# A change to a kernel

A Trainium2 kernel in raw Bass. Each change is traced through the code before it is run; then its result is given, and at the end why.

## The inputs

From the reference program:

~~~python
D_MODEL = 1024
BATCH = 1
SEQ = 256
DEPTH = 2
DEC_BATCH = 8
DEC_SEQ = 4
PAST_LEN = 256
PAGE_SIZE = 128
N_A_LAYERS = DEPTH // 2
N_B_LAYERS = DEPTH - N_A_LAYERS
GDN_DK = 128
GDN_DV = 128
GDN_HEADS = D_MODEL // GDN_DK
GDN_QK = GDN_HEADS * GDN_DK
GDN_VW = GDN_HEADS * GDN_DV
GDN_CONV_CH = 2 * GDN_QK + GDN_VW
GDN_IN = GDN_CONV_CH + GDN_VW + 2 * GDN_HEADS
CONV_W = 4
GDN_CHUNK = 64
DIFF_HEADS = 8
DIFF_DH = D_MODEL // (2 * DIFF_HEADS)
ROPE_THETA = 10000.0
Q_BLOCK = 128
N_GROUPS = 4
EXP_PER_GROUP = 8
N_EXPERTS = N_GROUPS * EXP_PER_GROUP
D_FF_EXPERT = 512
TOP_K = 2
MOE_BLOCK = 128
EPS = 1e-6
kernel_name = 'yoco_gdn_diffattn_hmoe_step'
F32 = jnp.float32
~~~

The reference program's inputs, by name, type and shape:

~~~text
x_prompt: float32 [1, 256, 1024]
x_sample: float32 [8, 4, 1024]
state_delta: float32 [1, 8, 8, 128, 128]
state_conv: float32 [1, 8, 3, 3072]
cache_k: float32 [20, 128, 8, 128]
cache_v: float32 [20, 128, 8, 128]
page_table: int32 [8, 2]
norm_a: float32 [1, 1024]
w_in_a: float32 [1, 1024, 4112]
conv_w_a: float32 [1, 4, 3072]
a_log: float32 [1, 8]
dt_bias: float32 [1, 8]
onorm_a: float32 [1, 128]
w_out_a: float32 [1, 1024, 1024]
kv_norm: float32 [1024]
w_kv: float32 [1024, 2048]
norm_b: float32 [1, 1024]
w_q_b: float32 [1, 1024, 1024]
lam_b: float32 [1, 4, 64]
subln_b: float32 [1, 128]
w_out_b: float32 [1, 1024, 1024]
norm_m: float32 [2, 1024]
w_rg: float32 [2, 1024, 4]
b_rg: float32 [2, 4]
w_re: float32 [2, 1024, 32]
b_re: float32 [2, 32]
w_gate_e: float32 [2, 32, 1024, 512]
w_up_e: float32 [2, 32, 1024, 512]
w_down_e: float32 [2, 32, 512, 1024]
final_norm: float32 [1024]
~~~

## The kernel

This version passes the check below. Parts that the changes do not touch are left out, as marked.

~~~python
import math
from contextlib import ExitStack
import numpy as np
import concourse.bass as bass
from concourse import mybir
F32 = mybir.dt.float32
U32 = mybir.dt.uint32
I32 = mybir.dt.int32
ACT = mybir.ActivationFunctionType
ALU = mybir.AluOpType
AX = mybir.AxisListType
D_MODEL = 1024
# ... lines 13 to 20 left out
DK = 128
# ... lines 22 to 24 left out
DH = 64
N_GROUPS = 4
EXP_PER_GROUP = 8
N_EXPERTS = 32
D_FF_EXPERT = 512
# ... lines 30 to 44 left out
SLOT_COUNT = 10
# ... lines 46 to 96 left out
def gdn_phase(nc, m):
    ctx, sems = ExitStack(), []
    with ctx:
        def sb(name, shape, dt=F32):
            return ctx.enter_context(nc.sbuf_tensor(f"gdn_{name}", shape, dt))
# ... lines 102 to 104 left out
        NT, rows, H = TOK_TILES, TILE_ROWS, HEADS
        at = [slice(128 * t, 128 * t + rows[t]) for t in range(NT)]
        resid, ident, ones = m["resid"], m["ident"], m["ones"]
# ... lines 108 to 192 left out
        B = [ctx.enter_context(nc.psum_tensor(f"gdn_bank{i}", [128, 512], F32)) for i in range(8)]
# ... lines 194 to 229 left out
        def _(sp):
# ... lines 231 to 317 left out
        def _(pool):
# ... lines 319 to 322 left out
            def tails(p):
                if p:
                    pool.wait_ge(s["ends_T"], 2 * p)
                for a in range(2):
                    pool.wait_ge(s["proj_kept"], 12 * p + 6 * a + 6)
                    pool.wait_ge(s["rows_kept"], 2 * p + 2)
# ... lines 329 to 331 left out
            def decay(p, a):
# ... lines 333 to 336 left out
                P.tensor_tensor(Sn[:, a], Sd[:, a], eLast[:, 2:, 2 * p + a:2 * p + a + 1].broadcast_to([128, DEC_BATCH, DK]), ALU.mult).then_inc(s["Sn_decayed"], 1)
            def spread(p, a):
# ... lines 339 to 341 left out
                P.tensor_tensor(uB[:, a], u[:, a, 2, :].unsqueeze(1).broadcast_to([128, 2, DK]),
                                row_seq.unsqueeze(2).broadcast_to([128, 2, DK]), ALU.mult).then_inc(s["uB_made"], 1)
# ... lines 344 to 353 left out
        def _(act):
            A = nc.scalar
            act.wait_ge(s["squares"], 1)
            A.activation(sq[:, 0:1], small[:, 0:1], ACT.Sqrt).then_inc(s["warm"], 1)
# ... lines 358 to 365 left out
            A.activation(ss[:, :], ss[:, :], ACT.Sqrt, scale=1.0 / D_MODEL, bias=small[:, 0:1]).then_inc(s["roots"], 1)
# ... lines 367 to 389 left out
            def logs(p):
                for a in range(2):
                    for j in range(2):
                        act.wait_ge(s["sums2"], 4 * p + 2 * a + j + 1)
                        A.activation(rn[:, a, j, :], PB[j][:, 0:T_ALL], ACT.Ln, bias=small[:, 0:1]).then_inc(s["logs2"], 1)
            def head_logs(p):
                for a in range(2):
# ... lines 397 to 399 left out
                    A.activation(osum[:, a, :], YB[a][:, 0:T_ALL], ACT.Ln, scale=1.0 / DK, bias=small[:, 0:1]).then_inc(s["olog"], 1)
            def roots(p):
                act.wait_ge(s["logs2"], 4 * p + 4)
                for a in range(2):
                    A.activation(rn[:, a], rn[:, a], ACT.Exp, scale=-0.5).then_inc(s["roots2"], 1)
            def head_roots(p):
                act.wait_ge(s["olog"], 2 * p + 2)
                A.activation(osum[:], osum[:], ACT.Exp, scale=-0.5).then_inc(s["oroot"], 1)
# ... lines 408 to 418 left out
            def turned(p):
                for a in range(2):
# ... lines 421 to 424 left out
                    for t in range(2):
                        kt, vt = YB[a][:, 256 * t:256 * t + 128], YB[a][:, 256 * t + 128:256 * t + 256]
                        A.activation(vb[:, a, t, :], vt, ACT.Copy, scale=beta[:, t, h:h + 1]).then_inc(s["kv_kept"], 1)
                        A.activation(kg[:, a, t, :], kt, ACT.Copy, scale=beG[:, t, h:h + 1]).then_inc(s["kv_kept"], 1)
                        A.activation(kd[:, a, t, :], kt, ACT.Copy, scale=eL[:, t, h:h + 1]).then_inc(s["kv_kept"], 1)
                act.wait_ge(s["kv_T"], 3 * p + 3)
                for a in range(2):
                    h = 2 * p + a
                    kt, vt = CB[0][0:T_DEC, 256 * a:256 * a + 128], CB[0][0:T_DEC, 256 * a + 128:256 * a + 256]
                    for dst, src, by in ((vb, vt, beta), (kg, kt, beG), (kd, kt, eL)):
                        A.activation(dst[0:T_DEC, a, 2, :], src, ACT.Copy, scale=by[0:T_DEC, 2, h:h + 1]).then_inc(s["kv_kept"], 1)
# ... lines 436 to 507 left out
        def _(dve):
            V = nc.vector
            n_links = [0]
            def link(ins):
                n_links[0] += 1
                ins.then_inc(s["v"], 1)
                dve.wait_ge(s["v"], n_links[0])
# ... lines 515 to 530 left out
            for t in range(NT):
                r = rows[t]
                V.tensor_scalar(rdiag[0:r, at[t]], ident[0:r, 0:r], ss[0:r, t:t + 1], None, ALU.mult).then_inc(s["diag_made"], 1)
# ... lines 534 to 562 left out
            def conv_rows(p):
# ... lines 564 to 568 left out
                V.tensor_copy(cw[:], v[:, :, :, 24:28]).then_inc(s["rows_kept"], 1)
                for a in range(2):
                    ins = V.tensor_copy(cin[:, a, :, DEC0:].rearrange("p s (b c) -> p s b c", c=DEC_STRIDE)[:, :, :, 0:3],
                                        v[:, a, :, 0:24].rearrange("p s (b c) -> p s b c", c=3))
                    ins.then_inc(s["rows_kept"], 1) if a else None
            def conv(p, i):
                a, j = UNITS[i]
                dve.wait_ge(s["rows_kept"], 2 * p + 2)
# ... lines 577 to 607 left out
            def product(p, a):
# ... lines 609 to 619 left out
                V.tensor_tensor(TU[:, a, :, 1, :], ident[:, :].unsqueeze(1).broadcast_to([128, 2, 128]), M[:, 0, a], ALU.subtract).then_inc(s["lev_made"], 1)
            def dec_product(p):
# ... lines 622 to 630 left out
                V.tensor_tensor(TU2[:, :, 1, :], ident[0:T_DEC, 0:T_DEC].unsqueeze(1).broadcast_to([T_DEC, 2, T_DEC]), M2[:, :, 0, :], ALU.subtract).then_inc(s["lev_made"], 1)
# ... lines 632 to 644 left out
            def first_T(p, a):
# ... lines 646 to 769 left out
        def _(pe):
            T = nc.tensor
            def keep_busy(count):
                for _ in range(count):
                    T.matmul(CB[1][:, 0:128], idle[:, :], idle[:, :], start=True, stop=True)
# ... lines 775 to 815 left out
            def norm_sums(p):
                for a in range(2):
                    pe.wait_ge(s["squares2"], 2 * p + a + 1)
                    for j in range(2):
# ... lines 820 to 827 left out
                        T.matmul(PB[j][:, 0:T_ALL], ones[:, :], qk2[:, a, j, :], start=True, stop=True).then_inc(s["sums2"], 1)
# ... lines 829 to 847 left out
            def chain(p):
# ... lines 849 to 867 left out
                for a in range(2):
                    T.transpose(CB[0][0:T_DEC, 256 * a:256 * a + 128], kT[:, a, at[2]], ident[:, :])
                    last = T.transpose(CB[0][0:T_DEC, 256 * a + 128:256 * a + 256], qkv[:, a, 2, at[2]], ident[:, :])
# ... lines 871 to 875 left out
                for a in range(2):
                    pe.wait_ge(s["lev_made"], 3 * p + a + 1)
                    for t in range(2):
                        T.transpose(NB[a][:, 128 * t:128 * t + 128], TU[:, a, t, 1, :], ident[:, :])
                    if a == 0:
                        pe.wait_ge(s["lev_made"], 3 * p + 3)
                    T.transpose(NB[a][0:T_DEC, 256:288], TU2[:, a, 1, :], ident[0:T_DEC, 0:T_DEC]).then_inc(s["T1_made"], 1)
                for n in range(1, LEVELS):
# ... lines 884 to 898 left out
                    if n == 2:
                        pe.wait_ge(s["ends_copied"], 8 * p + 8)
                        if more:
                            pe.wait_ge(s["rows_kept"], 2 * q + 2)
                        for a in range(2):
                            T.matmul(NB[a][:, 384:512], rep[0:T_DEC, :], kd[0:T_DEC, a, 2, :], start=True, stop=True)
                            for j in range(3):
                                last = T.transpose(NB[a][0:27, 128 * j:128 * j + 128], ends[:, a, j, :], ident[:, :])
# ... lines 907 to 982 left out
                for a in range(2):
                    pe.wait_ge(s["o2_made"], 2 * p + a + 1)
                    T.matmul(YB[a][:, 0:T_ALL], ones[:, :], o2[:, a, :], start=True, stop=True).then_inc(s["osum_made"], 1)
# ... lines 986 to 1014 left out
            for t in range(NT):
                r = rows[t]
                T.matmul(NB[0][0:r, 128 + 8 * t:136 + 8 * t], upto[0:r, at[t]], g[0:r, t, :], start=True, stop=True)
                T.matmul(NB[0][0:r, 152 + 8 * t:160 + 8 * t], ones[:, :] if t < 2 else dec_same[0:r, :], g[0:r, t, :], start=True, stop=True)
            T.matmul(NB[0][:, 192:256], ones[0:T_DEC, :], decg[:, :, :].rearrange("p b h -> p (b h)"), start=True, stop=True).then_inc(s["sums_made"], 1)
            project(0, 5)
            pe.wait_ge(s["decays_in"], 1)
            for t in range(NT):
                r = rows[t]
                last = T.transpose(YB[0][0:2 * H, at[t]], gb[0:r, t].rearrange("p x h -> p (x h)"), ident[0:r, 0:r])
# ... lines 1025 to 1037 left out
            for _ in range(14):
                T.matmul(CB[1][:, 0:128], ident[:, :], ones[:, :], start=True, stop=True)
# ... lines 1040 to 1069 left out
def attn_phase(nc, m):
    ctx, sems = ExitStack(), []
    with ctx:
        def sb(name, shape, dt=F32):
            return ctx.enter_context(nc.sbuf_tensor(f"at_{name}", shape, dt))
# ... lines 1075 to 1077 left out
        NT, rows, H = TOK_TILES, TILE_ROWS, HEADS
        at = [slice(128 * t, 128 * t + rows[t]) for t in range(NT)]
        resid, ident, ones = m["resid"], m["ident"], m["ones"]
# ... lines 1081 to 1087 left out
        rot = sb("rot", [128, 512])
# ... lines 1089 to 1114 left out
        BB = [ctx.enter_context(nc.psum_tensor(f"at_pair{i}", [128, 2, 512], F32)) for i in range(2)]
        B = [BB[0][:, 0, :], BB[0][:, 1, :], BB[1][:, 0, :], BB[1][:, 1, :]]
        STEPS = DEC_BATCH // 2
        assert STEPS == H // 2
        B += [ctx.enter_context(nc.psum_tensor(f"at_bank{i}", [128, 512], F32)) for i in range(4, 8)]
        s = {n: sem(n) for n in (
            "squares roots inverse turns_made xT_made xT_kept lam_in lam_out kv_made kv_kept rotated q_rotated stored "
            "dT_made dT_kept QB_clear QB_made K0_in K1_in V_in KT_made KTd_kept KTa_kept S_made S_kept S_exp a_made aT_made aT_kept od_made od_kept "
            "rows_kept od_T od_sq od_sum od_root od_done qk_T qkT_kept sc_made sc_kept sc_exp pa_made paT_made paT_kept o_made o_kept on_sq on_root on_made onT_made onT_kept "
# ... lines 1124 to 1128 left out
        kbanks, vbanks, qbanks, few = (B[5], B[6]), (B[7], B[2]), (B[1], B[0]), B[3]
        turned_keys, S_bank, V_bank = (B[4], B[5]), B[6], B[7]
        out_banks = (B[5], B[7], B[6], B[0])
        block = ctx.enter_context(nc.Block())
        @block.sync
        def _(sp):
# ... lines 1135 to 1182 left out
        def _(pool):
# ... lines 1184 to 1186 left out
        def _(act):
# ... lines 1188 to 1193 left out
            A.activation(rstd[:, :], ss[:, :], ACT.Sqrt, scale=1.0 / D_MODEL, bias=m["eps"][:, 0:1]).then_inc(s["roots"], 1)
# ... lines 1195 to 1197 left out
            def v_kept(half, t, made):
                act.wait_ge(s["kv_made"], made)
                src = vbanks[t] if t < 2 else few
                A.activation(v_t[0:rows[t], t, 512 * half:512 * half + 512], src[0:rows[t], :], ACT.Copy, scale=rstd[0:rows[t], t:t + 1]).then_inc(s["kv_kept"], 1)
# ... lines 1202 to 1206 left out
            A.copy(qTd[:, :, :], B[4][:, 0:256].rearrange("p (h r) -> p h r", h=H)).then_inc(s["dT_kept"], 1)
            for b in range(2):
                A.copy(XK[:, b, :, PAST_LEN:], B[4][:, 256:512].rearrange("p (h r) -> p h r", h=H)).then_inc(s["dT_kept"], 1)
# ... lines 1210 to 1216 left out
            def sample_exp(pair):
                act.wait_ge(s["S_kept"], pair + 1)
                A.activation(P[:, :], P[:, :], ACT.Exp, bias=mx[:, 1:2], scale=DH ** -0.5, accum_out=sm[:, 0:1]).then_inc(s["S_exp"], 1)
# ... lines 1220 to 1223 left out
            def head_exp(i, u):
                act.wait_ge(s["sc_kept"], 2 * i + u + 1)
                for t in range(2):
                    for c in range(2):
                        lo = SCORES * c + 128 * t
                        n = 128 * (t + 1)
                        A.activation(Pu[:, u, lo:lo + n], Pu[:, u, lo:lo + n], ACT.Exp, bias=mxu[:, u, 2 * t + c:2 * t + c + 1],
                                     scale=DH ** -0.5, accum_out=smu[:, u, 2 * t + c:2 * t + c + 1]).then_inc(s["sc_exp"], 1)
# ... lines 1232 to 1248 left out
            for i in range(STEPS):
# ... lines 1250 to 1256 left out
                    keys_kept(i + 1, 0, 3)
                    for u in range(2):
                        turned(i + 1, u)
                for u in range(2):
                    weights_kept(i, u)
# ... lines 1262 to 1271 stand in the diff
                for j in range(2):
                    act.wait_ge(s["onT_made"], 2 * t + j + 1)
                    A.activation(oT[:, 4 * j:4 * j + 4, at[t]], B[2 * t + j][:, :].rearrange("p (h r) -> p h r", h=4), ACT.Copy, scale=subln[:, 0:1]).then_inc(s["onT_kept"], 1)
        @block.vector
        def _(dve):
            V = nc.vector
            st = {"n": 0}
            def link(ins):
                st["n"] += 1
                ins.then_inc(s["v"], 1)
                dve.wait_ge(s["v"], st["n"])
            V.memset(ss[:], 1.0).then_inc(s["squares"], 1)
            dve.wait_ge(m["attn_in"], 16 * 5)
            for x in range(2):
                for t in range(NT):
                    for j in range(2 if t < 2 else 1):
                        dve.wait_ge(s["xT_made"], 2 * t + j + 1)
                        w = 4 if t < 2 else KT
                        V.tensor_tensor(XK[:, x, 4 * j:4 * j + w, at[t]], B[2 * t + j][:, 0:w * rows[t]].rearrange("p (k r) -> p k r", k=w),
# ... lines 1291 to 1306 left out
            def rotate(half, dst, bank, t, lane):
# ... lines 1308 to 1311 left out
                y = rot[0:r, :].rearrange("p (g a d) -> p g a d", g=G, a=2)
# ... lines 1313 to 1321 left out
            def tiles_rotated(dst, banks, done, before, made):
                for t in range(2):
                    dve.wait_ge(s["kv_made"], made + t)
# ... lines 1325 to 1351 left out
            def sample_scores(pair):
# ... lines 1353 to 1355 left out
                V.tensor_copy(P[:, 0:PAST_LEN], S_bank[:, 0:PAST_LEN])
                link(V.tensor_tensor(P[:, PAST_LEN:T_ALL], S_bank[:, PAST_LEN:T_ALL], m["new_keys"][:, pair, :], ALU.add))
# ... lines 1358 to 1364 left out
            def sample_turned(pair):
# ... lines 1366 to 1368 left out
                V.tensor_copy(aT[:, 0:2, :], S_bank[:, 288:416].rearrange("p (i r) -> p i r", i=2)).then_inc(s["aT_kept"], 1)
                V.tensor_copy(aT[0:T_DEC, 2, :], S_bank[0:T_DEC, 416:480]).then_inc(s["aT_kept"], 1)
            def sample_rows(pair):
                dve.wait_ge(s["od_made"], pair + 1)
                V.tensor_copy(rot[:, :], V_bank[:, :]).then_inc(s["rows_kept"], 1)
            def sample_out(pair):
                dve.wait_ge(s["od_T"], pair + 1)
                for b in range(2):
                    for f in range(2):
                        base, lo = 64 * b + 48 * f + 12, 16 * (b * f)
                        own = S_bank[:, lo:lo + 496].rearrange("p (j r) -> p j r", j=4)[:, :, base - lo:base - lo + DEC_SEQ]
# ... lines 1380 to 1427 left out
            dve.wait_ge(s["od_root"], 1)
            link(V.reciprocal(rot[:, 0:256], rot[:, 0:256]))
            V.scalar_tensor_tensor(oT[:, :, SEQ:], rot[:, 0:256].rearrange("p (h r) -> p h r", h=H), subln[:, 0:1], oT[:, :, SEQ:], ALU.mult, ALU.mult).then_inc(s["od_done"], 1)
# ... lines 1431 to 1437 left out
            for g in range(4):
                V.tensor_tensor(resid[0:T_DEC, 2, 256 * g:256 * g + 256], resid[0:T_DEC, 2, 256 * g:256 * g + 256], B[4][32 * g:32 * g + 32, 0:256], ALU.add).then_inc(s["out_kept"], 1)
# ... lines 1440 to 1445 left out
        def _(pe):
            T = nc.tensor
            for t in range(NT):
                xv = resid[0:rows[t], t, :].rearrange("p (c k) -> p k c", k=KT)
                for k in range(KT):
                    bank, col = (B[2 * t + k // 4], 128 * (k % 4)) if t < 2 else (B[4], T_DEC * k)
                    last = T.transpose(bank[:, col:col + rows[t]], xv[:, k, :], ident[0:rows[t], 0:rows[t]])
# ... lines 1453 to 1485 left out
            for col, src in ((0, q_t), (256, k_t)):
                for h in range(H):
                    last = T.transpose(B[4][:, col + 32 * h:col + 32 * h + 32], src[0:T_DEC, 2, 128 * h:128 * h + 128], ident[0:T_DEC, 0:T_DEC])
            last.then_inc(s["dT_made"], 1)
            project(1, 1)
            def keep_busy(bank, col, count):
                for _ in range(count):
                    T.matmul(bank[:, col:col + 128], ident[:, :], ones[:, :], start=True, stop=True)
            def turn_keys(pair, b, j):
# ... lines 1495 to 1497 left out
                for h in range(2):
                    for i in range(N_PAGES):
                        last = T.transpose(turned_keys[j % 2][:, 256 * h + 128 * i:256 * h + 128 * i + 128],
                                           Kc[:, b, i, 128 * (2 * j + h):128 * (2 * j + h) + 128], ident[:, :])
                last.then_inc(s["KT_made"], 1)
            def sample_scores(pair):
# ... lines 1504 to 1509 left out
                for h in range(4):
                    for b in range(2):
                        for f in range(2):
                            lane = 64 * b + 32 * f
                            last = T.matmul(S_bank[lane:lane + 32, 0:T_ALL], QB[:, 2 * pair + b, 4 * f + h, :], XK[:, b, 4 * f + h, :],
                                            start=(h == 0), stop=(h == 3), tile_position=(0, lane))
                last.then_inc(s["S_made"], 1)
            def sample_turned(pair):
                pe.wait_ge(s["a_made"], pair + 1)
                T.matmul(S_bank[:, 288:352], P[:, 0:128], m["halves"][:, :], start=True, stop=True)
                T.matmul(S_bank[:, 352:416], P[:, 128:256], m["halves"][:, :], start=True, stop=True)
                T.matmul(S_bank[0:T_DEC, 416:480], P[:, 256:T_ALL], m["halves"][:, :], start=True, stop=True).then_inc(s["aT_made"], 1)
# ... lines 1522 to 1534 left out
            def sample_out(pair):
                pe.wait_ge(s["rows_kept"], pair + 1)
                for j in range(4):
                    last = T.transpose(S_bank[:, 128 * j:128 * j + 128], rot[:, 128 * j:128 * j + 128], ident[:, :])
                last.then_inc(s["od_T"], 1)
            def turn(i, u):
                h = 2 * i + u
                if i:
                    pe.wait_ge(s["sc_kept"], h - 1)
                for j, src in enumerate((q_t, k_t)):
                    for t in range(2):
                        last = T.transpose(BB[u][:, 0, 256 * j + 128 * t:256 * j + 128 * t + 128], src[:, t, 128 * h:128 * h + 128], ident[:, :])
                last.then_inc(s["qk_T"], 1)
# ... lines 1548 to 1558 left out
            def weights_turned(i, u):
                pe.wait_ge(s["pa_made"], 2 * i + u + 1)
                for j, lo in enumerate((0, 128, 256)):
                    last = T.transpose(BB[u][:, 1, 128 * j:128 * j + 128], Pu[:, u, lo:lo + 128], ident[:, :])
# ... lines 1563 to 1575 left out
            turn(0, 0)
# ... lines 1577 to 1579 left out
            turn(0, 1)
            for j in range(4):
                turn_keys(0, 1, j)
            for i in range(STEPS):
                more = i < STEPS - 1
                sample_scores(i)
                for u in range(2):
                    scores(i, u)
# ... lines 1588 to 1601 stand in the diff
                for u in range(2):
                    weights_turned(i, u)
                if more:
                    for j in range(2):
                        turn_keys(i + 1, 1, j)
                sample_out(i)
                if more:
                    for j in range(2, 4):
                        turn_keys(i + 1, 1, j)
                for u in range(2):
# ... lines 1612 to 1617 stand in the diff
                for g in range(4):
                    last = T.matmul(B[4][32 * g:32 * g + 32, 0:256], oT[:, h, at[2]], w_out[:, h, 256 * g:256 * g + 256], start=(h == 0), stop=(h == H - 1),
                                    tile_position=(0, 32 * g))
            last.then_inc(s["out_made"], 1)
            for t in range(2):
                pe.wait_ge(s["on_made"], t + 1)
                for j in range(2):
                    for h in range(4):
                        last = T.transpose(B[2 * t + j][:, 128 * h:128 * h + 128], o_t[:, t, 128 * (4 * j + h):128 * (4 * j + h) + 128], ident[:, :])
                    last.then_inc(s["onT_made"], 1)
            for t in range(2):
                pe.wait_ge(s["onT_kept"], 2 * t + 2)
                for j in range(2):
# ... lines 1631 to 1636 stand in the diff
    ctx, sems = ExitStack(), []
    with ctx:
        def sb(name, shape, dt=F32):
            return ctx.enter_context(nc.sbuf_tensor(f"moe{layer}_{name}", shape, dt))
        def pb(name, shape, dt=F32):
            return ctx.enter_context(nc.psum_tensor(f"moe{layer}_{name}", shape, dt))
        def sem(name):
            sems.append(nc.alloc_semaphore(f"moe{layer}_{name}"))
            return sems[-1]
        NT, rows = TOK_TILES, TILE_ROWS
        at = [slice(128 * t, 128 * t + rows[t]) for t in range(NT)]
        resid, ident, ones = m["resid"], m["ident"], m["ones"]
# ... lines 1649 to 1666 left out
        both = sb("both", [128, NT, N_EXPERTS])
# ... lines 1668 to 1681 left out
        counts = sb("counts", [128, N_EXPERTS])
# ... lines 1683 to 1712 left out
        ps_gate = pb("ps_gate", [128, D_FF_EXPERT])
        ps_up = pb("ps_up", [128, D_FF_EXPERT])
        ps_hid = pb("ps_hid", [128, FT, 128])
        ps_y = pb("ps_y", [128, 2, 512])
        ps_tab = pb("ps_tab", [128, 512])
        ps_xT = [ps_x, ps_y[:].rearrange("p a (k r) -> p a k r", k=4), ps_gate[:, 0:KT * T_DEC].rearrange("p (a k r) -> p a k r", a=2, k=4)]
# ... lines 1719 to 1721 left out
        ps_count = ps_tab[:, 64:64 + N_EXPERTS]
        ps_over = ps_tab[:, 128:128 + 2 * OVER_GROUPS]
        flat_hid = ps_hid[:].rearrange("p k r -> p (k r)")
        flat_x = [ps_x[:, n].rearrange("p k r -> p (k r)") for n in range(2)]
        ps_sum = [flat_x[0], flat_x[1], ps_tab, ps_gate, ps_up]
        ps_sum_14 = [flat_x[0], flat_x[1], ps_tab, ps_gate, ps_y[:, 0, :]]
        ps_sum_last = [flat_x[1], ps_tab, ps_gate, flat_hid, flat_x[0], ps_up]
        LAST_SUMS = [(0, 0), (0, 1), (0, 2), (1, 2), (1, 0), (1, 1)]
# ... lines 1730 to 1736 stand in the diff
            return x.rearrange("p (c k) -> p k c", k=KT)
        def by_tile(x):
            return x.rearrange("p (k c) -> p k c", k=KT)
        used = [s["gate_made"], s["up_made"], s["y_made"]]
        down_half = [s["down_h0"], s["down_h1"]]
        slot_in, slot_in_b = m["slot_in"][layer], m["slot_in_b"][layer]
# ... lines 1743 to 1745 left out
        W = m["expert_views"][layer]
        LAST = MAIN_GROUPS - 1
# ... lines 1748 to 1751 left out
        def _(sp):
            m["prefetch"](sp, layer, (4, 5) if layer else (4, 5, 7, 8))
# ... lines 1754 to 1756 left out
            if layer == 0:
                m["attn_inputs"](sp)
            sp.wait_ge(s["xn_stored"], 16 * NT)
            sp.wait_ge(s["gx_T"], 1)
            m["prefetch"](sp, layer, (9,))
            def load(p, turns=None):
# ... lines 1763 to 1765 left out
                for half, done, landed in ((0, half_used[n], slot_in), (1, used[n], slot_in_b)):
                    sp.wait_ge(done, ahead + before + 1)
                    for e in range(2):
                        slot = (p + e) % SLOT_COUNT
                        expert = slice(2 * g + e, 2 * g + e + 1) if turns is None else bass.ds(turns * 10 + (2 * g + e), 1)
                        sp.dma_start(slots[:, slot:slot + 1, HALF * half:HALF * half + HALF], W[i // 2][:, expert, HALF * half:HALF * half + HALF]).then_inc(landed[slot], 16)
# ... lines 1772 to 1776 left out
            for h in range(2):
                for e in range(2):
                    slot = (94 + e) % SLOT_COUNT
                    if h == 0:
                        sp.wait_ge(used[(94 + e - SLOT_COUNT) % 6 // 2], (94 + e - SLOT_COUNT) // 6 + 1)
                    sp.dma_start(slots[:, slot, :].rearrange("p (k n) -> p k n", k=FT)[:, :, 512 * h:512 * h + 512],
                                 W[2][:, 2 * LAST + e, :].rearrange("p (k n) -> p k n", k=FT)[:, :, 512 * h:512 * h + 512]).then_inc(down_half[h], 16)
            if layer == 0:
                sp.wait_ge(s["gate_made"], MAIN_GROUPS)
                m["attn_weights"](sp, (0, 1), m["attn_w"])
                sp.wait_ge(s["up_made"], MAIN_GROUPS)
# ... lines 1788 to 1790 left out
            with sp.If(extra > 0):
                if layer == 0:
# ... lines 1793 to 1802 left out
                if layer == 0:
# ... lines 1804 to 1806 left out
        def _(pool):
            P = nc.gpsimd
            pool.wait_ge(m["router_in"][layer], 16 * 5)
# ... lines 1810 to 1816 left out
            P.memset(xg, 0.0).then_inc(s["cleared"], 1)
            pool.wait_ge(s["cleared"], 1)
            pool.wait_ge(s["xn_stored"], 16 * NT)
            pool.wait_ge(s["table_ready"], 1)
            def gather(n, row):
                if not isinstance(n, int) or n > 1:
                    pool.wait_ge(s["gathered"], n * 16 - 16)
                P.tensor_copy(rows_in[:, :], row).then_inc(s["in_copied"], 1)
                pool.wait_ge(s["in_copied"], n)
                pool.wait_ge(s["gx_T"], n)
                pool.sem_inc(s["waits_held"], 1)
                pool.indirect_dma_start(xg, None, xn_dram[:, :], bass.IndirectOffsetOnAxis(rows_in[:, :], 0),
                                        bounds_check=T_ALL - 1, oob_is_err=False).then_inc(s["gathered"], 16)
# ... lines 1830 to 1839 left out
        def _(act):
# ... lines 1841 to 1846 left out
            A.activation(rstd[:, :], ss[:, :], ACT.Sqrt, scale=1.0 / D_MODEL, bias=m["eps"][:, 0:1]).then_inc(s["roots"], 1)
            act.wait_ge(s["inverse"], 1)
            for t in range(NT):
                r = rows[t]
                A.activation(by_tile(xn[0:r, t, :]), strided(resid[0:r, t, :]), ACT.Copy, scale=rstd[0:r, t:t + 1]).then_inc(s["normed"], 1)
# ... lines 1852 to 1855 left out
            def rows_kept(g):
                act.wait_ge(s["gx_T"], g + 1)
                for k in range(4, KT):
                    last = A.activation(xgT[:, k, :], ps_x[:, 1, k - 4, :], ACT.Copy, scale=norm_T[:, k:k + 1])
                last.then_inc(s["gx1_kept"], 1)
            def silu(g):
                act.wait_ge(s["gate_made"], g + 1)
                A.activation(hid, ps_gate[:], ACT.Silu).then_inc(s["silued"], 1)
# ... lines 1864 to 1866 left out
            def kept(g):
                act.wait_ge(s["y_made"], g + 1)
                A.copy(y_sb[:, 512:1024], ps_y[:, 1]).then_inc(s["y1_kept"], 1)
            rows_kept(0)
            silu(0)
            rows_kept(1)
            kept(0)
            with act.Fori(1, LAST) as g:
                sel_kept(g - 1, flat_hid)
                silu(g)
                rows_kept(g + 1)
# ... lines 1878 to 1884 left out
            with act.If(extra > 0):
                with act.Fori(0, extra) as o:
                    rows_kept(o + MAIN_GROUPS)
# ... lines 1888 to 1891 left out
        def _(dve):
            V = nc.vector
            n = [0]
            def link(ins):
                n[0] += 1
                ins.then_inc(s["v"], 1)
                dve.wait_ge(s["v"], n[0])
# ... lines 1899 to 1908 left out
            dve.wait_ge(m["router_in"][layer], 16 * 5)
# ... lines 1910 to 1935 left out
            V.tensor_tensor(both[:], oneh[:, 0], oneh[:, 1], ALU.add).then_inc(s["hots"], 1)
# ... lines 1937 to 1943 left out
            link(V.scalar_tensor_tensor(pos0[:], ps_rank[:, :, 0:2], BELOW, both[:, :, 0:2], ALU.add, ALU.mult))
# ... lines 1945 to 1947 left out
            last.then_inc(s["sel0_made"], 1)
# ... lines 1949 to 1952 left out
            for k in range(TOP_K):
                for t in range(NT):
                    last = V.tensor_scalar(place[:, k, t, :], m["lanes"][:, :], lpos[:, k, t:t + 1], None, ALU.is_equal)
                last.then_inc(s["placed"], 1)
# ... lines 1957 to 1970 left out
            def overflow():
                V.tensor_scalar(nover[:], counts[:], float(SLOTS), None, ALU.is_gt)
                link(V.tensor_tensor(ktmp[:], oneh[:], rank[:].unsqueeze(1).broadcast_to([128, TOP_K, NT, N_EXPERTS]), ALU.mult))
                link(V.tensor_reduce(rk[:], ktmp[:], AX.X, ALU.add))
                for j in range(2, OVER_LEVELS + 1):
                    link(V.scalar_tensor_tensor(nover[:], counts[:], float(SLOTS * j), nover[:], ALU.is_gt, ALU.add))
                V.tensor_scalar(spare[:], rk[:], float(SLOTS), None, ALU.is_ge)
                link(V.tensor_tensor_scan(cend[:], nover[:], nover[:], 0.0, ALU.add, ALU.bypass))
                link(V.tensor_tensor(cstart[:], cend[:], nover[:], ALU.subtract))
                link(V.tensor_tensor(ktmp[:], oneh[:], by_expert(cstart[:, :]), ALU.mult))
                link(V.tensor_reduce(opos[:], ktmp[:], AX.X, ALU.add))
                link(V.scalar_tensor_tensor(opos[:], opos[:], float(SLOTS), rk[:], ALU.mult, ALU.add))
                link(V.tensor_scalar(opos[:], opos[:], -float(SLOTS), None, ALU.add))
                link(V.tensor_tensor(oge[:], bk(opos[:], OVER_GROUPS + 1), m["block_starts"][:, :].unsqueeze(1).unsqueeze(1).broadcast_to([128, TOP_K, NT, OVER_GROUPS + 1]), ALU.is_ge))
                V.tensor_tensor(colhot_o[:], oge[:, :, :, 0:OVER_GROUPS], oge[:, :, :, 1:OVER_GROUPS + 1], ALU.subtract)
                link(V.tensor_reduce(olow[:], oge[:, :, :, 1:OVER_GROUPS], AX.X, ALU.add))
                link(V.tensor_tensor(colhot_o[:], colhot_o[:], bk(spare[:], OVER_GROUPS), ALU.mult))
                link(V.scalar_tensor_tensor(olow[:], olow[:], -128.0, opos[:], ALU.mult, ALU.add))
                V.tensor_tensor(gcol_o[:], colhot_o[:], bk(gate[:], OVER_GROUPS), ALU.mult)
                for k in range(TOP_K):
                    for t in range(NT):
                        V.tensor_scalar(place_o[:, k, t, :], m["lanes"][:, :], olow[:, k, t:t + 1], None, ALU.is_equal)
                    for j in range(2):
                        last = V.tensor_tensor(entry_o[:, k, :, j, :], colhot_o[:, k], bc(m["token_no"][:, k, j, :], OVER_GROUPS), ALU.mult)
                last.then_inc(s["over_placed"], 1)
                V.tensor_tensor(obf[:], cend[0:1, :].unsqueeze(1).broadcast_to([1, 2 * OVER_GROUPS, N_EXPERTS]),
                                m["block_no"][0:1, :].unsqueeze(2).broadcast_to([1, 2 * OVER_GROUPS, N_EXPERTS]), ALU.is_le)
                V.memset(ovalf[:], 0.0)
                link(V.tensor_reduce(ngf[:, 0:1], nover[0:1, :], AX.X, ALU.add))
                V.tensor_reduce(ovalf[:, 1:2 * OVER_GROUPS + 1], obf[:], AX.X, ALU.add)
                for j in range(OVER_GROUPS):
# ... lines 2002 to 2009 stand in the diff
                dve.wait_ge(s["silued"], g + 1)
                V.tensor_tensor(hid, hid, ps_up[:], ALU.mult).then_inc(s["hidden"], 1)
            def turned(g):
                dve.wait_ge(s["hid_T"], g + 1)
                V.tensor_copy(hidT, ps_hid[:]).then_inc(s["hid_kept"], 1)
# ... lines 2015 to 2025 left out
            def kept(g, made):
                dve.wait_ge(made, g + 1)
                V.tensor_copy(y_sb[:, 0:512], ps_y[:, 0]).then_inc(s["y0_kept"], 1)
            def add(g, i, banks, extra_sum=0):
                dve.wait_ge(s["sum_made"], g * 5 + (i + 1 + extra_sum))
                if i < 4:
                    h, t = SUMS[i]
                    half = resid[:, t, 512 * h:512 * h + 512]
                    V.tensor_tensor(half, half, banks[i][:, :], ALU.add).then_inc(s["summed"], 1)
                else:
# ... lines 2036 to 2046 stand in the diff
            turned(0)
            rows_kept(1)
            selection(0, True, lpos, gcol[:, :, :, 0])
            kept(0, s["y_made"])
            with dve.Fori(1, LAST) as g:
                for i in range(3):
# ... lines 2053 to 2057 left out
                rows_kept(g + 1)
                selection(g, False, lpos, gcol[:, :, :, bass.ds(g, 1)].rearrange("p k t o -> p k (t o)"))
                kept(g, s["y_made"])
# ... lines 2061 to 2066 left out
            V.tensor_copy(y_sb[:, 0:512], ps_y[:, 0]).then_inc(s["y0_kept"], 1)
# ... lines 2068 to 2079 left out
            with dve.If(extra > 0):
                with dve.Fori(0, extra) as o:
                    g = o + MAIN_GROUPS
                    rows_kept(g)
# ... lines 2084 to 2086 left out
                    kept(g, s["y_made"])
# ... lines 2088 to 2092 left out
        def _(pe):
            T = nc.tensor
            def transposes(t):
                xv = resid[0:rows[t], t, :].rearrange("p (c k) -> p k c", k=KT)
                for k in range(KT):
                    last = T.transpose(ps_xT[t][:, k // 4, k % 4, 0:rows[t]], xv[:, k, :], ident[0:rows[t], 0:rows[t]])
# ... lines 2099 to 2111 left out
            def keep_busy(count):
                for _ in range(count):
                    T.matmul(ps_gate[:, 0:128], ident[:, :], ones[:, :], start=True, stop=True)
            pe.wait_ge(s["xT_kept"], 2 * NT)
            keep_busy(26)
            pe.wait_ge(s["hots"], 1)
            T.matmul(ps_rank, m["before"][:, :], both[:], start=True, stop=False)
            T.matmul(ps_rank[:, 1, :], ones[:, :], both[:, 0, :], start=False, stop=False)
# ... lines 2120 to 2126 stand in the diff
                pe.wait_ge(s["gathered"], g * 16)
                for k in range(KT):
                    last = T.transpose(ps_x[:, k // 4, k % 4, :], xgv[:, k, :], ident[:, :])
                last.then_inc(s["gx_T"], 1)
            def stage(g, n, ps, slot, filled):
                for k in range(KT):
                    if k % 4 == 0:
                        if n == 0:
                            pe.wait_ge((s["gx0_kept"], s["gx1_kept"])[k // 4], g + 1)
                        for e in range(2):
                            pe.wait_ge((slot_in, slot_in_b)[k // 4][slot[2 * n + e]], filled[2 * n + e])
                    for e in range(2):
                        last = T.matmul(ps[64 * e:64 * e + 64, :], xgT[:, k, 64 * e:64 * e + 64],
                                        slots[:, slot[2 * n + e], 512 * k:512 * k + 512], start=(k == 0), stop=(k == KT - 1))
                    if k % 4 == 3:
                        last.then_inc((half_used, used)[k // 4][n], 1)
            def hid_T(g):
                pe.wait_ge(s["hidden"], g + 1)
                for k in range(FT):
                    last = T.transpose(ps_hid[:, k, :], hidv[:, k, :], ident[:, :])
                last.then_inc(s["hid_T"], 1)
            def down(slot, h):
                for k in range(FT):
                    for e in range(2):
                        last = T.matmul(ps_y[64 * e:64 * e + 64, h, :], hidT[:, k, 64 * e:64 * e + 64],
                                        slots[:, slot[4 + e], 1024 * k + 512 * h:1024 * k + 512 * h + 512], start=(k == 0), stop=(k == FT - 1))
                return last
            def products(g, slot, filled):
                pe.wait_ge(s["hid_kept"], g + 1)
                for k in range(FT):
                    if k % 2 == 0:
                        for e in range(2):
                            pe.wait_ge((slot_in, slot_in_b)[k // 2][slot[4 + e]], filled[4 + e])
                    for h in range(2):
                        for e in range(2):
                            last = T.matmul(ps_y[64 * e:64 * e + 64, h, :], hidT[:, k, 64 * e:64 * e + 64],
                                            slots[:, slot[4 + e], 1024 * k + 512 * h:1024 * k + 512 * h + 512], start=(k == 0), stop=(k == FT - 1))
                    if k % 2 == 1:
                        last.then_inc((s["y_half"], s["y_made"])[k // 2], 1)
            def sel_T(g, dst):
                pe.wait_ge(s["sel_built"], g + 1)
                for t in range(NT):
                    last = T.transpose(dst[:, at[t]], place[0:rows[t], 0, t, :], ident[0:rows[t], 0:rows[t]])
# ... lines 2170 to 2183 left out
            def gate_up(g, slot, filled):
# ... lines 2185 to 2189 left out
                stage(g, 0, ps_gate, slot, filled)
# ... lines 2191 to 2196 left out
                stage(g, 1, ps_up, slot, filled)
# ... lines 2198 to 2201 left out
                pe.wait_ge(s["summed"], g * 8 - 6)
            def pieces(g):
                return [(6 * g + i) % SLOT_COUNT for i in range(6)], [fill(6 * g + i) for i in range(6)]
            pe.wait_ge(s["normed"], NT)
            pe.wait_ge(s["tail_cleared"], 2)
            pe.wait_ge(s["sel0_made"], 1)
# ... lines 2208 to 2222 stand in the diff
                for k in range(TOP_K):
                    last = T.matmul(ps_over, place_o[0:rows[t], k, t, :], entry_o[0:rows[t], k, t].rearrange("p a c -> p (a c)"),
                                    start=(k == 0 and t == 0), stop=(k == TOP_K - 1 and t == NT - 1))
            last.then_inc(s["extras_made"], 1)
            hid_T(0)
            rows_T(1)
            products(0, slot, filled)
            pe.wait_ge(s["over_ready"], 1)
            slot, filled = pieces(1)
            gate_up(1, slot, filled)
            rows_T(2)
            products(1, slot, filled)
            with pe.Fori(0, 2) as j:
                for c in range(5):
                    slot, filled = pieces(c + 2)
                    later = [j * 48 + f for f in filled]
                    g = j * 5 + (c + 2)
                    gate_up(g, slot, later)
                    rows_T(g + 1)
                    products(g, slot, later)
            for g in range(12, LAST):
                slot, filled = pieces(g)
                gate_up(g, slot, filled)
                rows_T(g + 1)
                products(g, slot, filled)
            slot, filled = pieces(LAST)
# ... lines 2249 to 2252 left out
            stage(LAST, 0, ps_gate, slot, filled)
# ... lines 2254 to 2260 left out
            stage(LAST, 1, ps_up, slot, filled)
# ... lines 2262 to 2265 left out
            for h in range(2):
                pe.wait_ge(down_half[h], 32)
                down(slot, h).then_inc((s["y_h0"], s["y_made"])[h], 1)
            pe.wait_ge(s["sel_kept"], MAIN_GROUPS)
            for i in range(6):
                h, t = LAST_SUMS[i]
                if i in (0, 3):
                    pe.wait_ge((s["y0_kept"], s["y1_kept"])[h], MAIN_GROUPS)
                if t < 2:
                    last = T.matmul(ps_sum_last[i][:, :], selT[:, at[t]], y_sb[:, 512 * h:512 * h + 512], start=True, stop=True)
                else:
                    for q in range(2 * h, 2 * h + 2):
# ... lines 2278 to 2283 stand in the diff
                pe.wait_ge(s["summed"], 8 * MAIN_GROUPS)
                with pe.Fori(0, extra) as o:
                    slot = list(range(6))
                    filled = [o * 16 + 16 * (11 if i < 4 else 10) for i in range(6)]
                    g = o + MAIN_GROUPS
                    pe.wait_ge(s["summed"], g * 8)
                    rows_T(g)
                    stage(g, 0, ps_gate, slot, filled)
                    stage(g, 1, ps_up, slot, filled)
                    hid_T(g)
                    products(g, slot, filled)
# ... lines 2295 to 2300 left out
def final_phase(nc, m):
    ctx, sems = ExitStack(), []
    with ctx:
# ... lines 2304 to 2306 left out
        NT, rows = TOK_TILES, TILE_ROWS
# ... lines 2308 to 2310 left out
        cleared, squares, mean_made, roots, inverse, norm_in, normed, stored = (sem(n) for n in (
            "cleared", "squares", "mean_made", "roots", "inverse", "norm_in", "normed", "stored"))
        block = ctx.enter_context(nc.Block())
        @block.sync
        def _(sp):
# ... lines 2316 to 2322 left out
        def _(act):
            act.wait_ge(cleared, 1)
# ... lines 2325 to 2329 left out
            nc.scalar.activation(ss[:, :], ss[:, :], ACT.Sqrt).then_inc(roots, 1)
        @block.vector
        def _(dve):
            nc.vector.memset(ss[:], 1.0).then_inc(cleared, 1)
# ... lines 2334 to 2345 left out
def decoder_step(nc, m, shapes):
    m["xn_dram"] = nc.dram_tensor("xn_rows", (T_ALL, D_MODEL), F32, kind="Internal").ap()
    m["decay_rows"] = nc.dram_tensor("decay_rows", (2, HEADS, T_ALL), F32, kind="Internal").ap()
    with ExitStack() as ctx:
        def sb(name, shape):
            return ctx.enter_context(nc.sbuf_tensor(name, shape, F32))
# ... lines 2352 to 2391 left out
        m["slot_in"] = [[ctx.enter_context(nc.semaphore(f"slot{n}_in_{i}")) for n in range(SLOT_COUNT)] for i in range(LAYERS)]
        m["slot_in_b"] = [[ctx.enter_context(nc.semaphore(f"slot{n}_in_b_{i}")) for n in range(SLOT_COUNT)] for i in range(LAYERS)]
        m["router_in"] = [ctx.enter_context(nc.semaphore(f"router_in_{i}")) for i in range(LAYERS)]
        def prefetch(eng, layer, pieces):
            for p in pieces:
                e = 2 * (p // 6) + p % 2
                for half, landed in ((slice(0, SLOT_COLS // 2), m["slot_in"]), (slice(SLOT_COLS // 2, SLOT_COLS), m["slot_in_b"])):
                    eng.dma_start(m["slots"][:, p:p + 1, half], m["expert_views"][layer][p % 6 // 2][:, e:e + 1, half]).then_inc(landed[layer][p], 16)
        def router_inputs(eng, layer):
            done = m["router_in"][layer]
            eng.dma_start(m["norm_col"], m["norm_m"][layer].rearrange("(p t) -> p t", t=KT)).then_inc(done, 16)
            eng.dma_start(m["w_router"][:, :, 0:N_GROUPS], m["w_rg"][layer].rearrange("(p t) n -> p t n", t=KT)).then_inc(done, 16)
            eng.dma_start(m["w_router"][:, :, N_GROUPS:], m["w_re"][layer].rearrange("(p t) n -> p t n", t=KT)).then_inc(done, 16)
            eng.dma_start(m["b_router"][:, 0:N_GROUPS], m["b_rg"][layer:layer + 1, :].broadcast_to([128, N_GROUPS])).then_inc(done, 16)
            eng.dma_start(m["b_router"][:, N_GROUPS:], m["b_re"][layer:layer + 1, :].broadcast_to([128, N_EXPERTS])).then_inc(done, 16)
# ... lines 2407 to 2416 left out
        def attn_weights(eng, pieces, done):
            for n in pieces:
# ... lines 2419 to 2429 left out
_OUTS = [("y_prompt", (1, SEQ, D_MODEL)), ("y_sample", (DEC_BATCH, DEC_SEQ, D_MODEL)),
         ("sd_prompt", (1, 1, HEADS, DK, DK)), ("sc_prompt", (1, 1, CONV_W - 1, CONV_CH)),
         ("k_prompt", (1, SEQ, HEADS, 2 * DH)), ("v_prompt", (1, SEQ, HEADS, 2 * DH)),
         ("sd_sample", (1, DEC_BATCH, HEADS, DK, DK)), ("sc_sample", (1, DEC_BATCH, CONV_W - 1, CONV_CH)),
         ("k_sample", (DEC_BATCH, DEC_SEQ, HEADS, 2 * DH)), ("v_sample", (DEC_BATCH, DEC_SEQ, HEADS, 2 * DH))]
def kernel(**inputs):
# ... lines 2436 to 2450 left out
    return tuple(r.results[0][f"out_{name}_dram"] for name, _ in _OUTS)
~~~

## The check

Each version is built for the chip and then run in the instruction-level simulator with its race detector on. The run must end, and the outputs must be finite and agree with the reference within bounds. A version can fail by a data race, a semaphore race, a deadlock, NaN or inf, wrong values, a read of memory that it has not written, or a refusal by the build. The simulator fills memory that was never written with NaN and refuses most reads of bytes that still belong to an earlier tile.

## Change 1, to the kernel above

~~~diff
--- before.py
+++ after.py
@@ -1262,10 +1262,11 @@
                 if more:
                     keys_kept(i + 1, 1, 1)
                     keys_kept(i + 1, 1, 3)
+                else:
+                    act.wait_ge(s["od_sum"], 1)
+                    A.activation(rot[:, 0:256], S_bank[:, 0:256], ACT.Sqrt, scale=1.0 / DK, bias=m["eps"][:, 0:1]).then_inc(s["od_root"], 1)
                 for u in range(2):
                     head_out(i, u)
-            act.wait_ge(s["od_sum"], 1)
-            A.activation(rot[:, 0:256], S_bank[:, 0:256], ACT.Sqrt, scale=1.0 / DK, bias=m["eps"][:, 0:1]).then_inc(s["od_root"], 1)
             act.wait_ge(s["on_sq"], 2 * H)
             A.activation(o_ss[:, :, :], o_ss[:, :, :], ACT.Sqrt, scale=1.0 / DK, bias=m["eps"][:, 0:1]).then_inc(s["on_root"], 1)
             for t in range(2):
@@ -1588,14 +1589,14 @@
                 if more:
                     for j in range(2):
                         turn_keys(i + 1, 0, j)
+                    turn(i + 1, 0)
                 else:
                     keep_busy(B[5], 0, 8)
                 sample_turned(i)
                 if more:
                     for j in range(2, 4):
                         turn_keys(i + 1, 0, j)
-                    for u in range(2):
-                        turn(i + 1, u)
+                    turn(i + 1, 1)
                 else:
                     keep_busy(B[5], 0, 8)
                 sample_values(i)
@@ -1612,6 +1613,7 @@
                     head_out(i, u)
             pe.wait_ge(s["od_sq"], 1)
             T.matmul(S_bank[:, 0:256], ones[:, :], rot2[:, 0:256], start=True, stop=True).then_inc(s["od_sum"], 1)
+            keep_busy(B[1], 0, 20)
             pe.wait_ge(s["od_done"], 1)
             pe.wait_ge(s["wout_in"], 16)
             for h in range(H):
@@ -1631,6 +1633,7 @@
                     for h in range(H):
                         last = T.matmul(out_banks[2 * t + j][:, :], oT[:, h, at[t]], w_out[:, h, 512 * j:512 * j + 512], start=(h == 0), stop=(h == H - 1))
                     last.then_inc(s["out_made"], 1)
+            keep_busy(B[1], 0, 16)
     nc.clear_and_free_semaphores(sems)
     nc.all_engine_barrier(sem_only=True)
 def moe_phase(nc, m, layer):
@@ -1730,7 +1733,7 @@
         SUMS = [(h, t) for h in range(2) for t in range(2)]
         s = {n: sem(n) for n in (
             "squares ss_cleared tail_cleared roots inverse normed xn_stored xT_made xT_kept folded logits_made logits_kept gdiff gexped tdiff texped hots ranked "
-            "sel0_made placed tabbed table_ready v cleared waits_held in_copied gathered gx_T gx0_kept gx1_kept gate_made up_made y_made "
+            "sel0_made first_T counted counts_kept placed tabbed table_ready v cleared waits_held in_copied gathered gx_T gx0_kept gx1_kept gate_made up_made y_made "
             "silued hidden hid_T hid_kept y0_kept y1_kept gcur_made parts_made sel_built sel_T sel_kept over_placed extras_made over_ready down_h0 down_h1 y_h0 "
             "sum_made summed over_done reloaded gate_half up_half y_half").split()}
         def strided(x):
@@ -2002,8 +2005,8 @@
                     link(V.scalar_tensor_tensor(ovalf[:, 0:1], ngf[:, 0:1], 2.0 * j, ovalf[:, 0:1], ALU.is_gt, ALU.add))
                 link(V.tensor_scalar(ovalf[:, 1:2 * OVER_GROUPS + 1], ovalf[:, 1:2 * OVER_GROUPS + 1], float(N_EXPERTS - 1), None, ALU.min))
                 link(V.tensor_copy(steer[:], ovalf[:]))
-            def rows_kept(g):
-                dve.wait_ge(s["gx_T"], g + 1)
+            def rows_kept(g, made=s["gx_T"]):
+                dve.wait_ge(made, g + 1)
                 V.tensor_tensor(xgT[:, 0:4, :], ps_x[:, 0], norm_T[:, 0:4].unsqueeze(2).broadcast_to([128, 4, 128]), ALU.mult).then_inc(s["gx0_kept"], 1)
             def hidden(g):
                 dve.wait_ge(s["up_made"], g + 1)
@@ -2036,11 +2039,14 @@
                     for q in range(4):
                         part = resid[0:T_DEC, 2, 256 * q:256 * q + 256]
                         V.tensor_tensor(part, part, banks[i][32 * q:32 * q + 32, 0:256], ALU.add).then_inc(s["summed"], 1)
-            rows_kept(0)
+            rows_kept(0, s["first_T"])
+            dve.wait_ge(s["counted"], 1)
+            V.tensor_copy(counts[:], ps_count).then_inc(s["counts_kept"], 1)
+            dve.wait_ge(s["counts_kept"], 1)
+            dve.wait_ge(s["gx_T"], 1)
+            overflow()
             dve.wait_ge(s["tabbed"], 1)
             V.tensor_scalar(table[:].rearrange("p a c -> p (a c)"), ps_tab[:, 0:2 * MAIN_GROUPS], NOWHERE, None, ALU.add).then_inc(s["table_ready"], 1)
-            link(V.tensor_copy(counts[:], ps_count))
-            overflow()
             hidden(0)
             dve.wait_ge(s["extras_made"], 1)
             V.tensor_scalar(table_o[:].rearrange("p a c -> p (a c)"), ps_over, NOWHERE, None, ALU.add).then_inc(s["over_ready"], 1)
@@ -2120,7 +2126,8 @@
             T.matmul(ps_rank[:, 2, :], ones[:, :], both[:, 0, :], start=False, stop=False)
             T.matmul(ps_rank[:, 2, :], ones[:, :], both[:, 1, :], start=False, stop=True).then_inc(s["ranked"], 1)
             for t in range(NT):
-                T.matmul(ps_count, ones[0:rows[t], :], both[0:rows[t], t, :], start=(t == 0), stop=(t == NT - 1))
+                last = T.matmul(ps_count, ones[0:rows[t], :], both[0:rows[t], t, :], start=(t == 0), stop=(t == NT - 1))
+            last.then_inc(s["counted"], 1)
             xgv = by_tile(xg)
             hidv = hid.rearrange("p (c k) -> p k c", k=FT)
             def rows_T(g):
@@ -2208,15 +2215,18 @@
             for k in range(KT):
                 for t in range(NT):
                     last = T.matmul(ps_x[:, k // 4, k % 4, :], by_tile(xn[:, t, :])[:, k, :], sel0[:, t, :], start=(t == 0), stop=(t == NT - 1))
+                if k == 3:
+                    last.then_inc(s["first_T"], 1)
             last.then_inc(s["gx_T"], 1)
+            slot, filled = pieces(0)
+            stage(0, 0, ps_gate, slot, filled)
             pe.wait_ge(s["placed"], TOP_K)
+            pe.wait_ge(s["counts_kept"], 1)
             for t in range(NT):
                 for k in range(TOP_K):
                     last = T.matmul(ps_tab[:, 0:2 * MAIN_GROUPS], place[0:rows[t], k, t, :], entry[0:rows[t], k, t].rearrange("p a c -> p (a c)"),
                                     start=(k == 0 and t == 0), stop=(k == TOP_K - 1 and t == NT - 1))
             last.then_inc(s["tabbed"], 1)
-            slot, filled = pieces(0)
-            stage(0, 0, ps_gate, slot, filled)
             stage(0, 1, ps_up, slot, filled)
             pe.wait_ge(s["over_placed"], 1)
             for t in range(NT):
@@ -2278,6 +2288,9 @@
                         last = T.matmul(ps_sum_last[i][32 * q:32 * q + 32, 0:256], selT[:, at[2]], y_sb[:, 256 * q:256 * q + 256], start=True, stop=True,
                                         tile_position=(0, 32 * q))
                 last.then_inc(s["sum_made"], 1)
+            if layer == 0:
+                for _ in range(28):
+                    T.matmul(ps_y[:, 0, 0:128], ident[:, :], ones[:, :], start=True, stop=True)
             pe.wait_ge(s["over_ready"], 1)
             extra = pe.value_load(steer[0:1, 0:1], min_val=0, max_val=OVER_GROUPS)
             with pe.If(extra > 0):
~~~

### Trace

1. Hunks, in order.
- ACT attention: the `od_sum` wait and the Sqrt from `S_bank` (B[6]) into `rot[:, 0:256]` move into the last trip, before `head_out(3, u)`.
- PE attention: `turn(i + 1, 0)` moves ahead of `sample_turned(i)`; `turn(i + 1, 1)` stays behind it.
- PE: `keep_busy(B[1], 0, 20)` after `od_sum`, and `keep_busy(B[1], 0, 16)` at the end.
- MoE: semaphores `first_T`, `counted`, `counts_kept`.
- DVE `rows_kept` takes the semaphore as an argument.
- DVE MoE order becomes rows, counts, overflow, table.
- PE: the last count matmul increments `counted`; `first_T` fires after k = 3; `stage(0, 0)` goes before the table matmuls; a wait on `counts_kept` is added.
- PE layer 0: 28 matmuls into `ps_y[:, 0, 0:128]`.

2. Moved Sqrt: can ACT block something that `od_sum` needs? PE raises `od_sum` after its own `head_out(3, 0)` and `head_out(3, 1)` and after `od_sq >= 1`. A cycle would need one of these to wait for ACT's `head_out(3, u)`. The bodies and the producer of `od_sq` are left out, so the cycle is not shown. As for `rot`, its transposes by PE in `sample_out(3)` precede the `od_sum` matmul on PE, and matmuls complete in program order. The write of `rot` is therefore behind its PE reads. DVE reads it after `od_root`.

3. `turn(i + 1, 0)`: h = 2(i+1), wait `sc_kept >= h - 1`. For i = 0 that is 1, for i = 1 it is 3, for i = 2 it is 5: exactly the keep of scores (i, 0), whose matmuls PE issued just before. For u = 1 the values are 2, 4, 6, as before. It writes BB[0][:, 0, :], whose scores the wait has released. Deadlock would need DVE to wait for `aT_made` of pair i before it keeps scores (i, 0); that order stands in lines left out. At i = 3 `more` is false and neither turn runs.

4. `keep_busy(B[1], 0, 20)`: B[1] is BB[0][:, 1, :], where `weights_turned(3, 0)` put its transposes. PE must have waited on their keep for head_out's operands, presumably; those lines are left out. A second reader would be whoever takes head_out's result, if it lies in that bank. ACT's `head_out(3, 0)` now comes after `od_sum`, just when these matmuls run, so a result in B[1] read by ACT would collide. The output bank and its reader are not printed. This stays a possible fault.
The 16 later matmuls follow the wait `onT_kept >= 4` for t = 1, which covers ACT's read of B[1] (count 2). `out_banks` are B[5], B[7], B[6], B[0], none of them B[1]. These are safe.

5. Semaphore budget: the MoE list counts 18 + 18 + 17 + 7 = 60, plus 40 slot semaphores and 2 router ones. This is under the 256 on the core, of which some are reserved, by itself, and phase semaphores are freed at phase end. All three new names appear in the split string.

6. `first_T`: after k = 3, bank `ps_x[:, 0]` is complete. DVE reads only `ps_x[:, 0]`, while PE continues with k = 4..7 in `ps_x[:, 1]`, a different 2 KiB bank. ACT's half still waits `gx_T >= 1`. The count of `gx_T` is unchanged, so later `gx_T` waits keep their values.

7. Startup cycle check. PE: `stage(0, 0)` needs `gx0_kept >= 1` (DVE, after `first_T`) and `gx1_kept >= 1` (ACT, after `gx_T`), both reachable. It then needs `placed` and `counts_kept`; DVE supplies both before `overflow()`. DVE's overflow needs `gx_T` and its own links. DVE then waits `tabbed`, which PE gives without `over_placed`. PE waits `over_placed` after `stage(0, 1)`. Pool's `table_ready` comes from DVE before `rows_T(1)` needs it. No cycle appears.

8. `counts`: `ps_count` is `ps_tab[:, 64:96]`. PE raises `counted` on the last count matmul; DVE copies, raises `counts_kept` and waits for it before overflow reads `counts`. PE waits `counts_kept` before writing `ps_tab[:, 0:2 * MAIN_GROUPS]`. Columns differ but the bank is the same, and this pair is ordered.

9. The same question for the other users of that bank. `ps_over = ps_tab[:, 128:...]` lies in it too, since `ps_tab` is one [128, 512] fp32 bank. Before the change DVE ran: read of the table (`table_ready`), copy of the counts, `overflow()`, inside which `over_placed` is raised. So PE's `pe.wait_ge(s["over_placed"], 1)` implied, by DVE's order and the link waits, that the table read was finished.
Now DVE runs `overflow()` first, so `over_placed` goes to 1, then waits `tabbed`, then reads `ps_tab[:, 0:2 * MAIN_GROUPS]`. PE runs the table matmuls, `tabbed`, `stage(0, 1, ps_up, ...)`, the wait on `over_placed`, and the `ps_over` matmuls.

10. Does anything else order the table read before those matmuls? `stage(0, 1)` has n = 1, so it skips the `gx` waits and waits only for `slot_in` and `slot_in_b`, raised by weight loads of pieces 2 and 3. None derives from `table_ready`. `over_ready` is waited later. So the DVE read and the PE write, in one bank and the same quadrants, have no edge. The Trainium skill's PSUM page states that a TensorE write against a VectorE read in one bank and quadrant collides even at disjoint columns, and asks for guarding by bank. In time, sixteen K-steps of 512 columns usually separate them, so values would probably survive; the ordering is nevertheless gone.

11. Overflow running beside the table matmuls: it writes `place_o`, `entry_o` and scratch, while PE reads `place` and `entry`. Aliases between them are in omitted allocations. `silu(0)` can likewise now run while PE reads `entry`; `hid` is a view whose base is not printed.

12. Layer-0 filler into `ps_y[:, 0, 0:128]`: DVE's read of that half is covered by `y0_kept >= MAIN_GROUPS` at i = 0. `ps_sum_last` contains no `ps_y`. Safe.

13. Weighing: waits and counts all close, and no value error is visible. The strongest finding is step 9: `over_placed` no longer covers DVE's read of the `ps_tab` bank before PE's `ps_over` matmuls. Step 4 adds a possible second bank conflict. If the detector judges banks by ordering, a race is expected; if it judges only bytes or actual overlap in time, the version may pass. The forecast is a data race.

Verdict before the run: it fails with a data race (chance of passing: 42 in 100).

### Result

The version failed with a data race.

~~~text
PsumBankConflict: PSUM bank conflict (core 0): PE WRITE(moe0_ps_tab) and the earlier DVE READ(moe0_ps_tab) both use PSUM bank 7, partitions 0-31, and nothing orders them: the earlier instruction is DVE instruction #620 and engine PE is only synchronized with DVE instructions through #609.
Prior Instruction I-4310 : DVE TensorScalarPtr wait:S[moe0_tabbed]>=1 out=[dt.uint32@moe0_table_set:[[32, 128], [1, 32]]] in=[dt.float32@moe0_ps_tab_set:[[512, 128], [1, 32]], 1024] op0=AluOpType.add reverse0=False op1=AluOpType.bypass reverse1=False apply_transpose=False is_tensor_scalar_addr=False is_scalar_tensor_tensor=False is_tensor_tensor_scan=False negate_second_output=False  update:S[moe0_table_ready]++1
Current Instruction I-4685 :  PE Matmult wait:S[moe0_over_placed]>=1 out=[dt.float32@moe0_ps_tab_set+128:[[512, 128], [1, 8]]] in=[dt.float32@moe0_entry_o_set:[[48, 128], [1, 8]], dt.float32@moe0_y_sb_set:[[1024, 128], [1, 128]]] start_tensor_calc=True stop_tensor_calc=False tile_size=(128, 128) tile_position=(0, 0) 
~~~

## Trying a fix

Step 9 found it: I-4310, DVE #620, is the table read that raises `table_ready`; I-4685 is PE's first `ps_over` matmul, synchronized with DVE only through #609 by `over_placed`. PE needs a wait on `table_ready` there, which keeps the new DVE order.

~~~diff
--- before.py
+++ after.py
@@ -2230,4 +2230,5 @@
             stage(0, 1, ps_up, slot, filled)
             pe.wait_ge(s["over_placed"], 1)
+            pe.wait_ge(s["table_ready"], 1)
             for t in range(NT):
                 for k in range(TOP_K):
~~~

`table_ready` rises when the DVE read of bank 7 completes, so the overflow matmuls follow it. DVE needs only `tabbed` after `overflow()`, and PE raises that earlier, so no cycle forms; no count changes. The attention phase may not have been checked yet: `keep_busy(B[1], 0, 20)` could still meet a left-out reader of that bank, and the earlier `turn` depends on left-out keeps. A pass is more likely than not. Chance of passing: 73 in 100.

The patched version passed the check.

The patched version passed in the simulator and was not run on a chip. The added wait cures the fault. It gives up the unordered overlap of DVE's table read with the `ps_over` matmuls; the new order of `overflow()` and the earlier `stage(0, 0)` remain. The printed code shows no second place to mend. The forecast's worries about attention rested on left-out lines; no run tested those hunks alone.

## Why change 1 failed

The rule is the one that step 10 takes from the Trainium skill's PSUM page: order two engines that touch the same bank and quadrant, even at disjoint columns. Before the change, the table read and the linked counts copy stood ahead of `overflow()` on DVE, so `over_placed` implied that both had finished.

A chip can be harmed: where the two accesses overlap in time, that page gives `PSUM_COLLISION` and mostly wrong data for the reader. How often they would overlap was not run.

The trace in hindsight. Steps 9 and 10 decided it, and both findings hold: the lost implication of `over_placed`, then the check that `stage(0, 1)` brings no edge from `table_ready`.

Step 10 miscounts in passing: `stage(0, 1)` has eight K-steps of two matmuls each, so sixteen matmuls, not sixteen K-steps. Its "usually separate them" is a guess about timing: the read stands 11 DVE instructions past the last one that PE was synchronized with, so a PE held at `over_placed` could write before or during it.

Steps 2, 3, 4 and 11 leaned on left-out bodies or aliases. The 20 fillers in B[1], the early Sqrt, the split turns and the earlier `stage(0, 0)` all remain in the patched version, and the simulator found no fault in them there.

To carry over. When a block that raises a semaphore is moved ahead of another access on its engine, list every access that the semaphore's wait used to cover by queue order. Check each against what the waiting engine does later: reads and writes alike in the same PSUM bank and quadrant, whatever the columns, and conflicting accesses to the same bytes elsewhere.
